# A change to a kernel

A Trainium2 kernel in Tile. Each change is traced through the code before it is run; then its result is given, and at the end why.

## The inputs

From the reference program:

~~~python
D_MODEL = 2048
BATCH = 1
SEQ = 256
DEPTH = 2
N_A = DEPTH // 2
N_B = DEPTH - N_A
N_HEADS = 16
HEAD_DIM = D_MODEL // N_HEADS
CONV_WIDTH = 3
D_FF = 4 * D_MODEL
BLOCK_Q = 128
NORM_EPS = 1e-6
kernel_name = "yoco_shortconv_stickbreaking_sandwich"
_drawn_inputs = setup_inputs
def setup_inputs(seed: int = 0) -> dict:
    key = jax.random.key(seed)
    ks = jax.random.split(key, 16)
    D = D_MODEL
    f32 = jnp.float32
    def nrm(k, shape, fan_in):
        return jax.random.normal(k, shape, f32) * (fan_in ** -0.5)
    def gain(k, shape):
        return 1.0 + 0.02 * jax.random.normal(k, shape, f32)
    return {
        "x": jax.random.normal(ks[0], (BATCH, SEQ, D), f32),
        "a_w_in": nrm(ks[1], (N_A, D, 3 * D), D),
        "a_conv_w": nrm(ks[2], (N_A, CONV_WIDTH, D), CONV_WIDTH),
        "a_w_out": nrm(ks[3], (N_A, D, D), D),
        "kv_norm_g": gain(ks[4], (D,)),
        "w_kv": nrm(ks[5], (D, 2 * D), D),
        "b_w_q": nrm(ks[6], (N_B, D, D), D),
        "b_w_o": nrm(ks[7], (N_B, D, D), D),
        "mix_pre_g": gain(ks[8], (DEPTH, D)),
        "mix_post_g": gain(ks[9], (DEPTH, D)),
        "mlp_pre_g": gain(ks[10], (DEPTH, D)),
        "mlp_post_g": gain(ks[11], (DEPTH, D)),
        "mlp_w_up": nrm(ks[12], (DEPTH, D, D_FF), D),
        "mlp_w_down": nrm(ks[13], (DEPTH, D_FF, D), D_FF),
    }
def setup_inputs(seed=0):
    import zlib
    import numpy as np
    out = dict(_drawn_inputs(seed))
    spreads = {}
    factors = {'kv_norm_g': 17.354, 'mix_post_g': 2.961, 'mlp_pre_g': 3.238, 'mlp_post_g': 3.686}
    for name, (base, spread) in spreads.items():
        noise = np.random.default_rng([zlib.crc32(name.encode()), seed]).standard_normal(out[name].shape)
        drawn = base * np.exp(spread * noise) if base else spread * noise
        out[name] = __import__('jax').numpy.asarray(drawn.astype(out[name].dtype))
    for name, factor in factors.items():
        out[name] = (out[name] * factor).astype(out[name].dtype)
    return out
~~~

## The kernel

This version passes the check below. Parts that the changes do not touch are left out, as marked.

~~~python
import numpy as np
import concourse.bass as bass
import concourse.tile as tile
from concourse import mybir
from concourse._compat import with_exitstack
F32 = mybir.dt.float32
F32R = mybir.dt.float32r
AF = mybir.ActivationFunctionType
ALU = mybir.AluOpType
P = 128
D = 2048
T = 256
NB = T // P
# ... lines 14 to 17 left out
LEAD = 6
CH = 8
CW = CH * P
HALF = CW // 2
EDGE = 4
# ... lines 23 to 31 stand in the diff
G_MIX0, G_KV, G_MIX1, G_C0, G_C1, G_C2, G_MLP0, G_MLP1 = range(8)
NG = 8
B_POST0, B_MPOST0, B_POST1, B_MPOST1 = range(4)
class Buf:
    def __init__(self, cls, shape, dt, name, bank=None):
        self.cls, self.shape, self.dt, self.name, self.bank = cls, shape, dt, name, bank
        self.slot = self.tile = self.home = None
        self.writes, self.reads, self.users, self.owner = [], [], [], None
    def col(self, a=0, b=None):
        b = self.shape[1] if b is None else b
        return View(self, [(a, b)], lambda t: t[:, a:b])
    def view(self, spans, ap):
        return View(self, spans, ap)
class View:
    def __init__(self, buf, spans, ap):
        self.buf, self.spans, self.ap = buf, spans, ap
    def w(self):
        return self.ap(self.buf.tile)
    def r(self):
        t = self.ap(self.buf.tile)
        return t.bitcast(F32) if self.buf.dt == F32R else t
    def as3(self, pattern, **sizes):
        return View(self.buf, self.spans, lambda t: self.ap(t).rearrange(pattern, **sizes))
    def bc(self, n):
        return View(self.buf, self.spans, lambda t: self.ap(t).unsqueeze(1).to_broadcast([P, n, self.spans[0][1] - self.spans[0][0]]))
    def on(self, f):
        return View(self.buf, self.spans, lambda t: f(self.ap(t)))
# ... lines 59 to 65 stand in the diff
    def __init__(self, slots):
        self.slots = slots
        self.tasks = []
        self.clock = 0.0
        self.banks = [None] * 8
        self.fifo = {c: [] for c in slots}
# ... lines 72 to 77 stand in the diff
        t.start = t.end = None
        for v in reads:
            b = v.buf
# ... lines 81 to 83 left out
            if not b.home:
                b.reads += [(p, q, t) for p, q in v.spans]
            b.users.append(t)
        for b in own:
# ... lines 88 to 93 stand in the diff
                for p, q in v.spans:
                    for a, z, w in b.writes + b.reads:
                        if a < q and p < z:
                            t.preds.add(w)
            for p, q in v.spans:
                b.writes = [e for e in b.writes if not (p <= e[0] and e[1] <= q)]
                b.reads = [e for e in b.reads if not (p <= e[0] and e[1] <= q)]
                b.writes.append((p, q, t))
# ... lines 102 to 111 stand in the diff
        return t
    def _own(self, b, t):
        b.owner = t
        t.allocs.append(b)
        if b.bank is not None:
            old = self.banks[b.bank]
            if old is not None:
                t.preds.update(old.users)
            self.banks[b.bank] = b
        elif b.cls is not None:
            self.fifo[b.cls].append(b)
    def place(self):
        tasks, sem = self.tasks, self.SEM
        for t in reversed(tasks):
            d = t.ideal if t.eng == "PE" and not t.side else (t.due if t.due is not None else t.ideal + 25.0)
# ... lines 127 to 133 stand in the diff
        for t in tasks:
            for b in t.allocs:
                live[b] = len(set(b.users))
        turn = {c: 0 for c in self.slots}
        ready = {e: [] for e in ("PE", "DVE", "ACT", "SP", "POOL")}
# ... lines 139 to 149 left out
        table = None
        def slot_time(t):
# ... lines 152 to 158 left out
            at = 0.0
            for c, n in need.items():
                if len(free[c]) < n:
# ... lines 162 to 167 stand in the diff
                if e == "PE":
                    cands = [t for t in lst if t.side]
                    if nxt < len(main) and main[nxt].left == 0:
# ... lines 171 to 221 left out
            for x in t.succs:
                x.left -= 1
                lat = sem if x.eng != e or t.kb else 0.0
                if x.eng == "PE" and x.side:
# ... lines 226 to 239 stand in the diff
                if not live[b] and b.bank is None and b.cls is not None:
                    free[b.cls].append((last_use[b] + sem, b.slot))
# ... lines 242 to 255 left out
def seven(stage, i, q, j):
    if stage == "up":
        return UP_SEVEN if (q, j) != (0, 0) else ()
# ... lines 259 to 266 stand in the diff
    nc = tc.nc
    ctx.enter_context(tc.manual_schedule(engines=None))
    const = ctx.enter_context(tc.tile_pool(name="const", bufs=1))
    pages = ctx.enter_context(tc.tile_pool(name="pages", bufs=1))
    psum = ctx.enter_context(tc.tile_pool(name="ps", bufs=1, space=bass.MemoryType.PSUM))
    plan = Plan(SLOTS)
    def home(shape, dt, name):
        b = Buf(None, shape, dt, name)
        b.home = True
        b.tile = const.tile(shape, dt, name=name)
        return b
    def page(cls, shape, dt, name):
        return Buf(cls, shape, dt, name)
    def bank(i, name):
        return Buf("ps", [P, 512], F32, name, bank=i)
# ... lines 282 to 284 left out
    ones = home([P, P], F32, "ones")
    later = home([P, P], F32, "later")
    causal = home([P, P], F32, "causal")
# ... lines 288 to 293 stand in the diff
    used = [0]
    def g(i, k):
        return gv.view([(i * KD + k, i * KD + k + 1)], lambda t: t[:, i, k : k + 1])
# ... lines 297 to 300 left out
    def sub(v, a, b):
        lo = v.spans[0][0]
        return v.buf.col(lo + a, lo + b)
# ... lines 304 to 311 left out
    def act(out_, in_, func, scale=1.0, bias=0.0, accum=None, **kw):
# ... lines 313 to 322 left out
    def tt(out_, a, b, op, **kw):
        return plan.task(
            "DVE", dve(width(out_)), lambda: nc.vector.tensor_tensor(out_.w(), a.r(), b.r(), op=op),
            [a, b], [out_], **kw
        )
    def stt(out_, a, s, b, op0, op1, **kw):
        return plan.task(
            "DVE", dve(width(out_)) + 0.06,
            lambda: nc.vector.scalar_tensor_tensor(out_.w(), a.r(), val(s), b.r(), op0=op0, op1=op1),
            vs(a, s, b), [out_], **kw
        )
    def ts(out_, a, s0, s1, op0, op1=None, **kw):
        def fn():
            more = {"op1": op1} if op1 is not None else {}
            nc.vector.tensor_scalar(out_.w(), a.r(), val(s0), val(s1), op0=op0, **more)
        return plan.task("DVE", dve(width(out_), False), fn, vs(a, s0, s1), [out_], **kw)
# ... lines 339 to 342 left out
    def load(out_, src, **kw):
        return plan.task("SP", 0.06, lambda: nc.sync.dma_start(out_.w(), src), [], [out_], kb=width(out_) * 0.5, **kw)
    def load_add(out_, src, **kw):
        return plan.task(
            "POOL", 1.2, lambda: nc.gpsimd.dma_start(out_.w(), src, accum_op=ALU.add), [out_], [out_],
            kb=width(out_), **kw
        )
    def store(dst, v, **kw):
        return plan.task("SP", 0.06, lambda: nc.sync.dma_start(dst, v.r()), [v], [], kb=width(v) * 0.5, **kw)
    def mm(out_, lhsT, rhs, dur, start=True, stop=True, side=False, skip=False, **kw):
        return plan.task(
            "PE", dur,
# ... lines 355 to 368 stand in the diff
    once("DVE", 0.1, lambda: nc.vector.memset(eps.tile[:], EPS), [eps.col()])
    once("DVE", 0.2, lambda: nc.vector.memset(mean.tile[:], 1.0 / D), [mean.col()])
# ... lines 371 to 382 left out
    def lower(lo, raw, hi, gain=None):
# ... lines 384 to 387 left out
    def raw_page(name):
        return page("raw", [P, CW], F32, name)
    def split(raw, name, a=0, b=CW, parts=1, gains=None):
        hi, lo = page("hi", [P, CW], F32R, "h" + name), page("lo", [P, CW], F32R, "l" + name)
        n = (b - a) // parts
        for j in range(parts):
            c = (a + j * n, a + (j + 1) * n)
            gain = gains[j] if gains else None
            act(hi.col(*c), raw.col(*c), AF.Copy, scale=1.0 if gain is None else gain)
            lower(lo.col(*c), raw.col(*c), hi.col(*c), gain)
        return hi, lo
    def chunk(w, c, name, parts=1, gains=None):
        raw = raw_page("r" + name)
# ... lines 401 to 403 left out
        return split(raw, name, parts=parts, gains=gains)
# ... lines 405 to 408 left out
    def blk(X, k, i, b):
        o = at4(k % 4, i, b)
        return X[k // 4].view([(o, o + P)], lambda t: t[:, k % 4, i, b, :])
    def both(X, k, i):
        o = at4(k % 4, i)
        return X[k // 4].view([(o, o + NB * P)], lambda t: t[:, k % 4, i, :, :])
# ... lines 415 to 454 stand in the diff
                nc.tensor.matmul(
                    ps.w(), a.w(), w.w(), start=first and j == 0, stop=last and j == 2, skip_group_check=skip
                )
        plan.task("PE", PROD, fn, [xh, xl, hi, lo] + ([] if first else [ps]), [ps])
    class Group:
        def __init__(self, name, w, base, n, X, banks, evict, ks=1, gains=None, XS=None, sevens=(), seeds=None, qbanks=None, start=None):
# ... lines 461 to 464 left out
        def acc(self, b, c):
            if (b, c) not in self.ps:
                self.ps[b, c] = bank(self.banks[b][c], f"acc{b}{c}")
                if self.seeds is not None:
                    act(self.ps[b, c].col(), self.seeds[b][c], AF.Copy)
                    self.begun.add((b, c))
            return self.ps[b, c]
# ... lines 472 to 481 left out
        def half(self, b, c, i, last):
            hi, lo = self.parts(i)
            ps = self.acc(b, c)
            for k in range(self.ks):
                a = (k if self.ks == 2 else c) * HALF
                kk = i * self.ks + k
                product(
                    ps.col(), blk(self.X, kk, 0, b), blk(self.X, kk, 1, b), hi.col(a, a + HALF), lo.col(a, a + HALF),
                    self.first((b, c)), last and k == self.ks - 1, self.seeds is not None or bool(self.sevens),
                )
        def unit(self, b, i, last=False):
            for c in range(len(self.banks[b])):
# ... lines 494 to 517 stand in the diff
            def s(f):
                return form(self.XS, j, 0, f), form(self.XS, j, 1, f)
            def q(i):
                if i not in self.qs:
                    self.qs[i] = bank(self.qbanks[i], f"q{i}")
                return self.qs[i].col()
            def prod(ps, key, xs, part, half):
                hi, lo = part
                c = slice(half * HALF, (half + 1) * HALF)
# ... lines 527 to 541 stand in the diff
            lastseven = [j for j in order if j in self.sevens][-1]
            for b in range(NB):
# ... lines 544 to 570 left out
        def finish(self, b, c):
            self.evict(b, c, self.ps.pop((b, c)).col())
# ... lines 573 to 602 left out
    def run(groups, enter=False, leave=False):
# ... lines 604 to 612 left out
        for gr, i in units[first:last]:
            if i == 0 and gr.start is not None:
                gr.start()
            for b in range(NB):
                gr.unit(b, i, i == gr.n - 1)
            if i == gr.n - 1:
                for b, c in gr.order_out():
# ... lines 620 to 630 stand in the diff
        def __init__(self, name, post, src, dst, gain=None, tbanks=(0, 1), sevens=(), last=False, then=None):
            self.name, self.src, self.dst, self.gain, self.tbanks, self.sevens, self.last = name, src, dst, gain, tbanks, sevens, last
            self.post_row, self.turn, self.then = post, 0, then
            self.ss = [small(4) for _ in range(NB)]
            self.bias = [small() for _ in range(NB)]
            self.r = [small() for _ in range(NB)]
# ... lines 637 to 654 stand in the diff
            if scale is None:
                tt(mg.col(), ps, gp, ALU.mult, soon=1.0)
# ... lines 657 to 665 left out
        def finish(self, b):
# ... lines 667 to 669 left out
            for c in range(4):
                h = self.cols(self.h[b], c)
                stt(h, self.mg[b][c].col(), r, h, ALU.mult, ALU.add, soon=2.0 + c)
                if self.last:
                    store(rows512(self.dst, b, c), h, soon=3.0 + c)
# ... lines 675 to 712 stand in the diff
            r = self.hs[b]
            if self.gain is None:
                act(r, sub(s, 0, 1), AF.Sqrt, bias=eps.col(), scale=1.0 / D)
# ... lines 716 to 719 left out
    def convolution():
        rot = {"i": -1}
# ... lines 722 to 738 stand in the diff
        w = ws["in"]
        def load_x(q):
# ... lines 741 to 765 left out
        def enter(k):
            xp, gain = xpair[k // 2].col(k % 2 * T, (k % 2 + 1) * T).as3("p (b t) -> p b t", b=NB), g(G_MIX0, k)
# ... lines 768 to 778 left out
        def statistics():
            tt(acc.col(0, T), acc.col(0, T), acc.col(T, 2 * T), ALU.add)
            ps = bank(LEAD - 1, "ms")
            mm(ps.col(0, T), mean.col(), acc.col(0, T), 0.44)
            act(rstd, ps.col(0, T), AF.Sqrt, bias=eps.col())
            recip(rstd)
# ... lines 785 to 791 stand in the diff
            v = vring()
            tt(sub(v, 2, T + 2), sx, rstd2, ALU.mult)
            c = convs()
# ... lines 795 to 801 left out
            src = sb.as3("p (b t) -> p b t", b=NB)
# ... lines 803 to 806 left out
        pss = [next_bank("lead") for _ in range(LEAD)]
# ... lines 808 to 818 left out
        for i in range(LEAD // 3, KD):
            new = []
# ... lines 821 to 832 left out
    y = convolution()
    SETS = ([[0, 1], [2, 3]], [[4, 5], [6, 7]])
# ... lines 835 to 841 stand in the diff
        return SETS[s], qset(1 - s)
# ... lines 843 to 849 stand in the diff
                    n = 2 * j + c
                    if add is None:
                        st = page("c2", [P, 512], F32, "relu")
                        act(st.col(), ps, AF.Relu, soon=1.5)
                        st = st.col()
                    else:
# ... lines 856 to 862 stand in the diff
                    else:
                        act(r.col(), tr.col(), AF.Relu, soon=4.0)
# ... lines 865 to 867 left out
                    src = r.col().as3("p (k t) -> p k t", k=4)
                    act(piece(hid, n, 0, b), src, AF.Copy, soon=9.0)
                    tt(piece(hid, n, 1, b), src, piece(hid, n, 0, b), ALU.subtract, soon=10.0)
                    raws[b] = r
# ... lines 872 to 878 stand in the diff
                gr = Group(
                    f"u{i}{q}{j}", ws[f"up{i}{q}"], j * KD, KD, before.X, banks, up_evict(j, banks),
                    XS=before.XS, sevens=seven("up", i, q, j), qbanks=qb,
                )
                run([gr], enter=(q, j) == (0, 0))
            def down_evict(j):
                def evict(b, c, ps, add=None, op=None):
# ... lines 886 to 890 left out
                    to = part[j][b][c].col()
# ... lines 892 to 898 left out
            for j in range(2):
                banks, qb = next_set()
                seeds = None if q == 0 else [[part[j][b][c].col() for c in range(2)] for b in range(NB)]
                gr = Group(
                    f"d{i}{q}{j}", ws[f"dn{i}{q}"], j * KD, KD, hid, banks, down_evict(j),
                    XS=hidS, sevens=seven("dn", i, q, j), seeds=seeds, qbanks=qb,
# ... lines 905 to 911 stand in the diff
    def sublayer(norms, j):
        return lambda b, c, ps: norms.post(b, 2 * j + c, ps)
    mix0 = Norms("mix0", B_POST0, x, hs, gain=G_MLP0, sevens=UP_SEVEN)
    kv = Norms("kv", B_MPOST0, hs, hs)
    mix1 = Norms("mix1", B_POST1, hs, hs, gain=G_MLP1, sevens=UP_SEVEN)
    end = Norms("end", B_MPOST1, hs, out, last=True)
    def two_groups(name, w, X, norms):
        grs = []
# ... lines 920 to 926 stand in the diff
    run(outs, leave=True)
    mlp(0, mix0, kv)
    W3 = T + P
# ... lines 930 to 933 left out
    def abank(name):
        kind = "z" if name == "z" else "other"
        rot[kind] += 1
        return bank((4 if kind == "z" else 6) + rot[kind] % 2, name)
    A = {}
    chain = [None]
    def tabled(t):
        if chain[0] is not None and chain[0] not in t.preds:
            t.preds.add(chain[0])
            chain[0].succs.append(t)
        chain[0] = t
# ... lines 945 to 967 stand in the diff
            [(lo, lo + P), (lo + 2 * P, lo + 3 * P)],
            lambda t: t[:, lo : lo + W3].rearrange("p (a b) -> p a b", b=P)[:, 0:3:2, :],
        )
    cc = causal.view([(0, P)], lambda t: t[:].unsqueeze(1).to_broadcast([P, 2, P]))
    def scores(hd):
        z = bank(4 + hd % 2, "z")
        def fn():
            nc.tensor.matmul(z.tile[:, :T], kview(hd, 0, P).w(), qview(hd, 0, T).w(), start=True, stop=True)
# ... lines 976 to 999 stand in the diff
        def fn():
            nc.tensor.matmul(ex.tile[:], later_r.tile[:], first.w(), start=True, stop=False)
            nc.tensor.matmul(
                ex.tile[:].rearrange("p (a t) -> p a t", a=2)[:, :, P:], ones_r.tile[:],
                second.w().rearrange("p (a t) -> p a t", a=2), start=False, stop=True,
            )
# ... lines 1006 to 1018 stand in the diff
            nc.tensor.matmul(ot.tile[:, P:T], vv[1].w(), sub(a, T, W3).w(), start=False, stop=True)
        plan.task("PE", 0.68, fn, [a] + vv, [ot.col(0, T)], side=True)
# ... lines 1021 to 1041 stand in the diff
                then()
        return evict
    def slots(j):
# ... lines 1045 to 1047 left out
        for p in (a, b):
# ... lines 1049 to 1054 left out
            if p and p - 1 < NH // 4:
                for hd in pair(p - 1):
                    mixed(hd)
# ... lines 1058 to 1063 stand in the diff
    def values(j):
        banks = [[0, 1], [2, 3]] if j else [[4, 5], [6, 7]]
        return Group(f"v{j}", ws[f"v{j}"], 0, KD, kv.X, banks, lambda b, c, ps: keep_v(b, 2 * j + c, ps), gains=k_gains(G_KV, 1))
    groups = [values(0)]
    for j in range(4):
        for i, (kind, scale) in enumerate((("k", lambda b: kv.hs[b]), ("q", lambda b: rq[b]))):
            n = 2 * j + i
            banks = [[(2 * n + b) % 4] for b in range(NB)]
# ... lines 1072 to 1076 left out
    groups[1].start = to_attention
    groups.append(values(1))
# ... lines 1079 to 1088 stand in the diff
    mlp(1, mix1, end)
    plan.settle()
    plan.place()
    table = [None]
# ... lines 1093 to 1110 left out
    ks, ns = zip(*order)
# ... lines 1112 to 1115 left out
def banded(w, cols=CW, sevens=None):
# ... lines 1117 to 1120 left out
    for gi, pairs in enumerate(sevens or ()):
# ... lines 1122 to 1127 left out
def kernel(**inputs):
# ... lines 1129 to 1141 left out
    rows = [a["mix_post_g"][0], a["mlp_post_g"][0], a["mix_post_g"][1], a["mlp_post_g"][1]]
# ... lines 1143 to 1160 left out
    ap = {
        k: nc.dram_tensor(k, v.shape, _mybir.dt.from_np(v.dtype), kind="ExternalInput").ap()
        for k, v in arrays.items()
    }
    hs = nc.dram_tensor("hs", (T, D), _mybir.dt.float32, kind="Internal").ap()
# ... lines 1166 to 1172 left out
~~~

## The check

Each version is built for the chip and then run in the instruction-level simulator with its race detector on. The run must end, and the outputs must be finite and agree with the reference within bounds. A version can fail by a data race, a semaphore race, a deadlock, NaN or inf, wrong values, a read of memory that it has not written, or a refusal by the build. The simulator fills memory that was never written with NaN and refuses most reads of bytes that still belong to an earlier tile. Tile gives a tile its slot at its first write; tiles of one tag take their slots in the order in which the code first writes them, while other ready work may be reordered; a deadlock over slots is found when the kernel is built. The race detector takes semaphore waits and drains, with what follows from them, as order. Queue order serves between TensorE's matmuls and transposes, except in the row-tile case below; on another engine it does not order a compute instruction's write after an earlier compute instruction's read, whatever the distance. It also counts as data races, when nothing orders them, two engines on one PSUM bank and 32-partition quadrant, reads included; two matmuls from different row tiles of one tiling mode into one bank and quadrant; and two Pool instructions in which different Q7 cores both read or both write the same 16 partitions, the cores being counted from each operand's start partition. A wait on an engine's compute instruction covers its earlier compute instructions. Most reads of SBUF or PSUM bytes last written under another tensor's name are refused, padding included.

## Change 1, to the kernel above

~~~diff
--- before.py
+++ after.py
@@ -23,9 +23,10 @@
 FIRST = 2
 QUARTERS = FF // D
 PAIRS = KD // 2
-SLOTS = {"raw": 6, "hi": 6, "lo": 6, "x8": 12, "c2": 15}
+SLOTS = {"raw": 8, "r2": 2, "hi": 6, "lo": 6, "x8": 8, "x4": 6, "c2": 14}
 DMA_US = 0.0034
 PROD = 0.681
+LATER = 14.0
 TABLES = {AF.Sqrt: "sqrt_and_others", AF.Exp: "exp_and_others", AF.Ln: "natural_log"}
 IN_N = [j * KD + i for i in range(KD) for j in range(3)]
 IN_ORDER = [(k, n) for k in range(KD) for n in IN_N[:LEAD]] + [(k, n) for n in IN_N[LEAD:] for k in range(KD)]
@@ -59,7 +60,7 @@
 class Task:
     __slots__ = (
         "eng", "dur", "fn", "preds", "succs", "left", "est", "deadline", "allocs", "frees", "start", "end",
-        "seq", "kb", "table", "side", "due", "ideal",
+        "seq", "kb", "table", "side", "due", "ideal", "begun", "heirs",
     )
 class Plan:
     SEM = 0.18
@@ -72,6 +73,7 @@
     def task(self, eng, dur, fn, reads=(), writes=(), side=False, soon=None, kb=0.0, table=None, own=(), after=()):
         t = Task()
         t.eng, t.dur, t.fn, t.seq = eng, dur, fn, len(self.tasks)
+        t.begun, t.heirs = set(), []
         t.preds, t.succs, t.allocs, t.kb, t.table, t.side = set(after), [], [], kb, table, side
         t.due = self.clock + soon if soon is not None else None
         t.ideal = self.clock
@@ -88,6 +90,8 @@
             self._own(b, t)
         for v in writes:
             b = v.buf
+            if b.home and b.name == "dump":
+                continue
             if b.owner is None:
                 self._own(b, t)
             else:
@@ -102,10 +106,14 @@
             b.users.append(t)
         for v in (*reads, *writes):
             if v.buf.owner.__class__ is Task:
-                t.preds.add(v.buf.owner)
+                t.begun.add(v.buf.owner)
         t.preds.discard(t)
+        t.begun -= t.preds
+        t.begun.discard(t)
         for p in t.preds:
             p.succs.append(t)
+        for p in t.begun:
+            p.heirs.append(t)
         self.tasks.append(t)
         if eng == "PE":
             self.clock += dur
@@ -127,7 +135,7 @@
             for s in t.succs:
                 d = min(d, s.deadline - t.dur - sem)
             t.deadline = d
-            t.left = len(t.preds)
+            t.left = len(t.preds) + len(t.begun)
             t.est = 0.0
         free = {c: [(0.0, i) for i in range(n)] for c, n in self.slots.items()}
         live = {}
@@ -162,6 +170,14 @@
                     return None
                 at = max(at, free[c][n - 1][0])
             return at
+        def free_to_go(x):
+            lst = ready[x.eng]
+            i = len(lst)
+            if x.eng == "SP":
+                i = 0
+                while i < len(lst) and lst[i].deadline <= x.deadline:
+                    i += 1
+            lst.insert(i, x)
         while done < len(tasks):
             best = None
             for e, lst in ready.items():
@@ -226,14 +242,12 @@
                     lat += 0.35
                 x.est = max(x.est, t.end + lat)
                 if x.left == 0:
-                    lst = ready[x.eng]
-                    if x.eng == "SP":
-                        i = 0
-                        while i < len(lst) and lst[i].deadline <= x.deadline:
-                            i += 1
-                        lst.insert(i, x)
-                    else:
-                        lst.append(x)
+                    free_to_go(x)
+            for x in t.heirs:
+                x.left -= 1
+                x.est = max(x.est, s + 0.01)
+                if x.left == 0:
+                    free_to_go(x)
             for b in t.frees:
                 live[b] -= 1
                 last_use[b] = max(last_use.get(b, 0.0), t.end)
@@ -259,8 +273,8 @@
     if stage == "dn":
         return DN_SEVEN if (q, j) != (QUARTERS - 1, 1) else ()
     return ()
-UP_SEVEN = ()
-DN_SEVEN = ()
+UP_SEVEN = (0, 1, 2)
+DN_SEVEN = (0, 1, 2)
 SUMS_BY_DMA = ()
 @with_exitstack
 def trunk(ctx, tc, x, xT, vecs, rows, ws, hs, out):
@@ -288,6 +302,7 @@
     ident = home([P, P], F32, "ident")
     later_r = home([P, P], F32R, "later_r")
     ones_r = home([P, P], F32R, "ones_r")
+    dump = home([P, 512], F32, "dump")
     stats = home([P, 256], F32, "stats")
     stats.home = False
     stats.owner = True
@@ -355,14 +370,15 @@
             lambda: nc.tensor.matmul(out_.w(), lhsT.w(), rhs.w(), start=start, stop=stop, skip_group_check=skip),
             [lhsT, rhs] + ([] if start else [out_]), [out_], side=side, **kw
         )
-    def transposes(ps, src, n=4):
+    def transposes(tos, srcs):
         def fn():
-            for j in range(n):
+            for j, (to, src) in enumerate(zip(tos, srcs)):
                 nc.tensor.matmul(
-                    ps.w()[:, j * P : (j + 1) * P], src.r()[:, j * P : (j + 1) * P], ident.tile[:],
-                    is_transpose=True, start=j == 0, stop=True, skip_group_check=True,
+                    to.w(), src.r(), ident.tile[:], is_transpose=True, start=j == 0, stop=True, skip_group_check=True
                 )
-        return plan.task("PE", 0.109 * n, fn, [src, ident.col()], [ps], side=True)
+        return plan.task("PE", 0.109 * len(tos), fn, srcs + [ident.col()], tos, side=True)
+    def transposed(to, src):
+        transposes([to.col(j * P, (j + 1) * P) for j in range(4)], [sub(src, j * P, (j + 1) * P) for j in range(4)])
     def once(eng, dur, fn, writes, reads=()):
         return plan.task(eng, dur, fn, reads, writes)
     plan.task("ACT", 0.1, lambda: nc.scalar.dma_start(gv.tile[:], vecs.rearrange("p (g k) -> p g k", g=NG)), [], [gv.view([(0, NG * KD)], None)])
@@ -415,40 +431,31 @@
     def piece(X, c, i, b):
         return X[c].view([(at4(k, i, b), at4(k, i, b) + P) for k in range(4)], lambda t: t[:, :, i, b, :])
     FORM = {"s2": 0, "s4": 1, "s3": 2, "s1": 3}
-    def forms_tile(name):
-        return page("x8", [P, 2, 2, 4, P], F32R, name)
     def form(XS, j, i, f):
-        p, f = j % 2, FORM[f]
-        o = ((p * 2 + i) * 4 + f) * P
-        return XS[j // 2].view([(o, o + P)], lambda t: t[:, p, i, f, :])
-    def make_forms(XS, c, pairs, r0, r1, name):
+        o = (i * 4 + FORM[f]) * P
+        return XS[j].view([(o, o + P)], lambda t: t[:, i, FORM[f], :])
+    def make_forms(XS, pairs, r0, r1, name):
+        lo, n = pairs[0] % 2, len(pairs)
         def part(r, k):
-            lo = (pairs[0] % 2) * 2
-            n = len(pairs)
             return r.view(
-                [((lo + 2 * p + k) * P, (lo + 2 * p + k + 1) * P) for p in range(n)],
-                lambda t: t.rearrange("p (q k t) -> p q k t", k=2, t=P)[:, lo // 2 : lo // 2 + n, k, :],
+                [((lo + p) * 2 * P + k * P, (lo + p) * 2 * P + (k + 1) * P) for p in range(n)],
+                lambda t: t.rearrange("p (q k t) -> p q k t", k=2, t=P)[:, lo : lo + n, k, :],
             )
         a11, a12, a21, a22 = part(r0, 0), part(r0, 1), part(r1, 0), part(r1, 1)
         tt(a22, a21, a22, ALU.subtract)
         tt(a21, a21, a11, ALU.subtract)
         tt(a11, a11, a22, ALU.subtract)
         tt(a12, a12, a11, ALU.subtract)
-        XS[c] = forms_tile(name)
-        for r, f in ((r0, 0), (r1, 2)):
-            lo, n = pairs[0] % 2, len(pairs)
-            src = r.view(
-                [(lo * 2 * P, (lo + n) * 2 * P)], lambda t: t.rearrange("p (q k t) -> p q k t", k=2, t=P)[:, lo : lo + n]
-            )
-            hi, lw = [
-                XS[c].view(
-                    [(((lo + p) * 2 + i) * 4 * P + f * P, ((lo + p) * 2 + i) * 4 * P + (f + 2) * P) for p in range(n)],
-                    lambda t, i=i: t[:, lo : lo + n, i, f : f + 2, :],
-                )
-                for i in range(2)
-            ]
-            act(hi, src, AF.Copy)
-            tt(lw, src, hi, ALU.subtract)
+        for j in pairs:
+            XS[j] = page("x4", [P, 2, 4, P], F32R, f"{name}{j}")
+            for r, f in ((r0, 0), (r1, 2)):
+                src = r.col(j % 2 * 2 * P, (j % 2 + 1) * 2 * P).as3("p (k t) -> p k t", k=2)
+                hi, lw = [
+                    XS[j].view([((i * 4 + f) * P, (i * 4 + f + 2) * P)], lambda t, i=i, f=f: t[:, i, f : f + 2, :])
+                    for i in range(2)
+                ]
+                act(hi, src, AF.Copy)
+                tt(lw, src, hi, ALU.subtract)
     def product(ps, xh, xl, hi, lo, first, last, skip):
         def fn():
             for j, (a, w) in enumerate(((xh, hi), (xh, lo), (xl, hi))):
@@ -494,24 +501,21 @@
                 self.half(b, c, i, last)
         def seven(self, j, last):
             w, base = self.w, self.base + 2 * j
-            r0, r1, r2, r3 = [raw_page(f"r{self.name}{j}{z}") for z in "abcd"]
-            by_dma = j in SUMS_BY_DMA
-            load(r0.col(), w[base], own=(r0, r1, r2, r3))
-            if by_dma:
-                load(r1.col(0, HALF), w[base + 1][:, :HALF])
-                load(
-                    r2.view([(0, CW)], lambda t: t.rearrange("p (a n) -> p a n", a=2)),
-                    w[base + 1][:, HALF:].unsqueeze(1).to_broadcast([P, 2, HALF]),
-                )
-                load_add(r2.col(), w[base])
+            r0, r1, r2 = [raw_page(f"r{self.name}{j}{z}") for z in "abc"]
+            r3 = page("r2", [P, HALF], F32, f"r{self.name}{j}d")
+            load(r0.col(), w[base], own=(r0, r1, r2))
+            load(r1.col(), w[base + 1])
+            b11, b22, b21, b12 = r0.col(0, HALF), r0.col(HALF, CW), r1.col(0, HALF), r1.col(HALF, CW)
+            t1, t2, t3, t4 = r2.col(0, HALF), r2.col(HALF, CW), b12, r3.col()
+            if j in SUMS_BY_DMA:
+                load(t1, w[base + 1][:, HALF:])
+                load_add(t1, w[base][:, :HALF])
+                load_add(t3, w[base][:, HALF:])
             else:
-                load(r1.col(), w[base + 1])
-                tt(
-                    r2.view([(0, CW)], lambda t: t.rearrange("p (a n) -> p a n", a=2)),
-                    r1.col(HALF, CW).bc(2), r0.view([(0, CW)], lambda t: t.rearrange("p (a n) -> p a n", a=2)), ALU.add,
-                )
-            tt(r3.col(0, HALF), r2.col(0, HALF), r0.col(HALF, CW), ALU.add)
-            tt(r3.col(HALF, CW), r3.col(0, HALF), r1.col(0, HALF), ALU.add)
+                tt(t1, b12, b11, ALU.add)
+                tt(t3, b12, b22, ALU.add)
+            tt(t2, t1, b22, ALU.add)
+            tt(t4, t2, b21, ALU.add)
             X, k = self.X, 2 * j
             def a(b, q):
                 return blk(X, k + q, 0, b), blk(X, k + q, 1, b)
@@ -527,15 +531,15 @@
                 product(ps, *xs, hi.col(c.start, c.stop), lo.col(c.start, c.stop), self.first(key), last, True)
             x2 = split(r2, f"{self.name}{j}c")
             prod(q(5), "q5", s("s1"), x2, 0)
-            prod(q(7), "q7", s("s3"), x2, 1)
+            prod(q(6), "q6", s("s2"), x2, 1)
             x0 = split(r0, f"{self.name}{j}a")
             prod(q(1), "q1", a(0, 0), x0, 0)
             prod(self.acc(0, 1).col(), (0, 1), s("s4"), x0, 1)
-            x3 = split(r3, f"{self.name}{j}d")
-            prod(q(6), "q6", s("s2"), x3, 0)
-            prod(self.acc(1, 0).col(), (1, 0), a(1, 1), x3, 1)
-            x1 = split(r1, f"{self.name}{j}b", 0, HALF)
+            x1 = split(r1, f"{self.name}{j}b")
+            prod(q(7), "q7", s("s3"), x1, 1)
             prod(self.acc(0, 0).col(), (0, 0), a(0, 1), x1, 0)
+            x3 = split(r3, f"{self.name}{j}d", 0, HALF)
+            prod(self.acc(1, 0).col(), (1, 0), a(1, 1), x3, 0)
         def mixed(self):
             order = turns(self.sevens, PAIRS)
             self.qs = {}
@@ -620,11 +624,14 @@
                     gr.finish(b, c)
         if leave:
             gr = groups[-1]
-            for b in range(NB):
-                for c in range(2):
-                    for i in range(gr.n - EDGE, gr.n):
-                        gr.half(b, c, i, i == gr.n - 1)
-                    gr.finish(b, c)
+            for c in range(2):
+                for i in range(gr.n - EDGE, gr.n):
+                    gr.half(0, c, i, i == gr.n - 1)
+                gr.finish(0, c)
+            for i in range(gr.n - EDGE, gr.n):
+                gr.unit(1, i, i == gr.n - 1)
+            for c in range(2):
+                gr.finish(1, c)
     def rows512(ap, b, c):
         return ap[b * P : (b + 1) * P, c * 512 : (c + 1) * 512]
     class Norms:
@@ -637,18 +644,19 @@
             self.sq = [small(4) for _ in range(NB)]
             self.hs = [small() for _ in range(NB)]
             self.mg = [[None] * 4 for _ in range(NB)]
-            self.X, self.XS, self.raw = [None] * 4, [None] * 4, {}
+            self.X, self.XS, self.raw, self.tr = [None] * 4, {}, {}, {}
             self.h = None
         def prepare(self):
-            self.gpost = page("x8", [P, D], F32, "gpost")
-            load(self.gpost.col(), rows[self.post_row])
-            self.h = [page("x8", [P, D], F32, f"hh{b}") for b in range(NB)]
+            self.gpost = [page("x4", [P, CW], F32, "gpost") for _ in range(2)]
+            for z, t in enumerate(self.gpost):
+                load(t.col(), rows[self.post_row][:, z * CW : (z + 1) * CW])
+            self.h = [[page("x4", [P, CW], F32, f"hh{b}{z}") for z in range(2)] for b in range(NB)]
             for b in range(NB):
-                load(self.h[b].col(), self.src[b * P : (b + 1) * P, :])
+                for z, t in enumerate(self.h[b]):
+                    load(t.col(), self.src[b * P : (b + 1) * P, z * CW : (z + 1) * CW])
         def cols(self, t, c):
-            return t.col(c * 512, (c + 1) * 512)
+            return t[c // 2].col(c % 2 * 512, (c % 2 + 1) * 512)
         def post(self, b, c, ps, scale=None):
-            dump = page("c2", [P, 512], F32, "dump")
             mg = self.mg[b][c] = page("c2", [P, 512], F32, "mg")
             act(dump.col(), ps, AF.Square, scale=1.0 if scale is None else scale, accum=sub(self.ss[b], c, c + 1), soon=1.0)
             gp = self.cols(self.gpost, c)
@@ -675,38 +683,63 @@
                 else:
                     self.enter(b, c, h)
             if not self.last:
-                store(self.dst[b * P : (b + 1) * P, :], self.h[b].col(), soon=25.0)
+                for z, t in enumerate(self.h[b]):
+                    store(self.dst[b * P : (b + 1) * P, z * CW : (z + 1) * CW], t.col(), soon=25.0)
                 self.squares(b)
                 if b == NB - 1:
                     for c in sorted({j // 2 for j in self.sevens}):
-                        make_forms(self.XS, c, [j for j in self.sevens if j // 2 == c], self.raw[0, c], self.raw[1, c], "us")
+                        make_forms(self.XS, [j for j in self.sevens if j // 2 == c], self.raw[0, c], self.raw[1, c], "us")
         def enter(self, b, c, h):
             if self.X[c] is None:
                 self.X[c] = operand(f"u{c}")
-            ps = bank(self.tbanks[self.turn % len(self.tbanks)], "tr")
-            self.turn += 1
-            transposes(ps.col(), h)
             if any(j // 2 == c for j in self.sevens):
                 self.raw[b, c] = page("c2", [P, 512], F32, "uraw")
-            if self.gain is None:
-                src = ps.col().as3("p (k t) -> p k t", k=4)
-                act(piece(self.X, c, 0, b), src, AF.Copy)
-                tt(piece(self.X, c, 1, b), src, piece(self.X, c, 0, b), ALU.subtract)
+            def new():
+                self.turn += 1
+                return bank(self.tbanks[(self.turn - 1) % len(self.tbanks)], "tr")
+            def turned(k, src, bs):
+                wide = len(bs) == NB
+                hi, lw = [both(self.X, k, i) if wide else blk(self.X, k, i, bs[0]) for i in range(2)]
+                src = src.as3("p (b t) -> p b t", b=NB) if wide else src
+                gain = g(self.gain, k)
+                act(hi, src, AF.Copy, scale=gain)
+                stt(lw, src, gain, hi, ALU.mult, ALU.subtract)
+            def raw(k, src, b):
+                if (b, c) in self.raw and k // 2 in self.sevens:
+                    act(self.raw[b, c].col(k % 4 * P, (k % 4 + 1) * P), src, AF.Copy, scale=g(self.gain, k), soon=20.0)
+            ks = range(4 * c, 4 * c + 4)
+            if c == 0 or self.gain is None:
+                ps = new()
+                transposes([ps.col(j * P, (j + 1) * P) for j in range(4)], [sub(h, j * P, (j + 1) * P) for j in range(4)])
+                if self.gain is None:
+                    src = ps.col().as3("p (k t) -> p k t", k=4)
+                    act(piece(self.X, c, 0, b), src, AF.Copy)
+                    tt(piece(self.X, c, 1, b), src, piece(self.X, c, 0, b), ALU.subtract)
+                    return
+                for k in ks:
+                    turned(k, ps.col(k % 4 * P, (k % 4 + 1) * P), (b,))
+                for k in ks:
+                    raw(k, ps.col(k % 4 * P, (k % 4 + 1) * P), b)
                 return
-            for k in range(4 * c, 4 * c + 4):
-                j = k % 4
-                src, gain = ps.col(j * P, (j + 1) * P), g(self.gain, k)
-                act(blk(self.X, k, 0, b), src, AF.Copy, scale=gain)
-                stt(blk(self.X, k, 1, b), src, gain, blk(self.X, k, 0, b), ALU.mult, ALU.subtract)
-            if (b, c) in self.raw:
-                for k in range(4 * c, 4 * c + 4):
-                    if k // 2 in self.sevens:
-                        j = k % 4
-                        act(self.raw[b, c].col(j * P, (j + 1) * P), ps.col(j * P, (j + 1) * P), AF.Copy, scale=g(self.gain, k), soon=4.0)
+            if b == 0:
+                self.wait = getattr(self, "wait", {})
+                self.wait[c] = h
+                return
+            pss = [new(), new()]
+            for z in range(2):
+                transposes(
+                    [pss[z].col((m * NB + e) * P, (m * NB + e + 1) * P) for m in range(2) for e in range(NB)],
+                    [sub((self.wait[c], h)[e], (2 * z + m) * P, (2 * z + m + 1) * P) for m in range(2) for e in range(NB)],
+                )
+                for m in range(2):
+                    turned(4 * c + 2 * z + m, pss[z].col(m * NB * P, (m + 1) * NB * P), (0, 1))
+            for k in ks:
+                for e in range(NB):
+                    o = (k % 2 * NB + e) * P
+                    raw(k, pss[k % 4 // 2].col(o, o + P), e)
         def squares(self, b):
             s = self.sq[b]
             for c in range(4):
-                dump = page("c2", [P, 512], F32, "dump")
                 act(dump.col(), self.cols(self.h[b], c), AF.Square, accum=sub(s, c, c + 1), soon=25.0)
             tt(sub(s, 0, 2), sub(s, 0, 2), sub(s, 2, 4), ALU.add)
             tt(sub(s, 0, 1), sub(s, 0, 1), sub(s, 1, 2), ALU.add)
@@ -722,17 +755,17 @@
         def next_bank(name):
             rot["i"] += 1
             return bank(rot["i"] % 8, name)
-        store_a, store_b, store_c = [page("x8", [P, D], F32, f"tmp{z}") for z in "abc"]
-        def ring(buf, base, n, cols):
+        stores = [page("x4", [P, CW], F32, f"tmp{z}") for z in range(5)]
+        def ring(places):
             at = {"i": -1}
             def take():
                 at["i"] += 1
-                o = base + at["i"] % n * cols
-                return buf.col(o, o + cols)
+                return places[at["i"] % len(places)]
             return take
-        sums, halves = ring(store_a, 0, LEAD + 2, T), ring(store_b, 0, 3, T)
-        convs, vring = ring(store_b, 3 * T, 2, T), ring(store_c, 0, 2, T + 2)
-        rstd, rstd2 = store_b.col(5 * T, 6 * T), store_b.col(6 * T, 7 * T)
+        quarter = [stores[z].col(q * T, (q + 1) * T) for z in range(4) for q in range(4)]
+        vplaces = [stores[4].col(z * (T + 2), (z + 1) * (T + 2)) for z in range(2)]
+        sums, halves, convs, vring = ring(quarter[:8]), ring(quarter[8:11]), ring(quarter[11:13]), ring(vplaces)
+        rstd, rstd2 = quarter[13], quarter[14]
         u = [operand(f"u{c}") for c in range(4)]
         acc = page("c2", [P, 2 * T], F32, "sumsq")
         xpair, wsplit = {}, {}
@@ -785,7 +818,7 @@
             tt(rstd2, rstd, rstd, ALU.mult)
             state["scale"] = True
         for o in (0, T + 2):
-            v = store_c.col(o, o + 2)
+            v = stores[4].col(o, o + 2)
             plan.task("DVE", 0.1, lambda v=v: nc.vector.memset(v.w(), 0.0), [], [v])
         def conv_tile(i, sx, sc, sb):
             tt(sx, sx, sc, ALU.mult)
@@ -835,7 +868,7 @@
     def qset(s):
         (a, b), (c, d) = SETS[s]
         return {5: a, 7: b, 1: c, 6: d}
-    side = {"set": 0}
+    side = {"set": 1}
     def next_set():
         s = side["set"]
         side["set"] = 1 - s
@@ -843,7 +876,7 @@
     def mlp(i, before, after):
         part = [[[None] * 2 for _ in range(NB)] for _ in range(2)]
         for q in range(QUARTERS):
-            hid, hidS, raws = [None] * 4, [None] * 4, {}
+            hid, hidS, raws = [None] * 4, {}, {}
             dn_sevens = sorted({p for j in range(2) for p in seven("dn", i, q, j)})
             def up_evict(j, banks):
                 def evict(b, c, ps, add=None, op=None):
@@ -856,7 +889,7 @@
                         st = add
                         tt(st, ps, add, op, soon=1.5)
                     tr = bank(banks[b][c], "tr")
-                    transposes(tr.col(), st)
+                    transposed(tr, st)
                     r = page("c2", [P, 512], F32, "hid")
                     if add is None:
                         act(r.col(), tr.col(), AF.Square, soon=4.0)
@@ -872,7 +905,7 @@
                     if b == NB - 1:
                         pairs = [p for p in dn_sevens if p // 2 == n]
                         if pairs:
-                            make_forms(hidS, n, pairs, raws[0], raws[1], "hs")
+                            make_forms(hidS, pairs, raws[0], raws[1], "hs")
                 return evict
             for j in range(2):
                 banks, qb = next_set()
@@ -905,7 +938,7 @@
                 )
                 leave = (q, j) == (QUARTERS - 1, 1)
                 if leave:
-                    after.tbanks = [SETS[side["set"]][b][c] for b in range(2) for c in range(2)]
+                    after.tbanks = [banks[b][c] for b in range(NB) for c in range(2)]
                 if q == QUARTERS - 1 and j == 0:
                     after.prepare()
                 run([gr], leave=leave)
@@ -920,7 +953,7 @@
         for j in range(2):
             banks, _ = next_set()
             grs.append(Group(f"{name}{j}", w, j * KD, KD, X, banks, sublayer(norms, j)))
-        norms.tbanks = [SETS[side["set"]][b][c] for b in range(2) for c in range(2)]
+        norms.tbanks = [banks[b][c] for b in range(NB) for c in range(2)]
         return grs
     outs = two_groups("o", ws["out"], y, mix0)
     outs[0].start = mix0.prepare
@@ -945,23 +978,22 @@
         return t
     def to_attention():
         masks()
-        A["k"] = page("x8", [P, D], F32, "kT")
-        A["q"] = page("x8", [P, D], F32, "qT")
-        A["l"] = page("x8", [P, D], F32, "lb")
+        A["k"] = [page("x4", [P, CW], F32, "kT") for _ in range(2)]
+        A["q"] = page("x4", [P, CW], F32, "qT")
+        A["l"] = [page("x4", [P, CW], F32, "lb") for _ in range(3)] + [page("c2", [P, 512], F32, "lb") for _ in range(2)]
         A["g"] = page("x8", [P, D], F32R, "gone")
-        A["l2"] = [page("c2", [P, 512], F32, "lb") for _ in range(3)]
+        A["t"], A["m"] = [page("c2", [P, 512], F32, z) for z in ("tk", "lm")]
         for b in range(NB):
             r = small()
             ts(r, kv.hs[b], float(P) ** -0.5, None, ALU.mult)
             rq.append(r)
     def kview(hd, a, b):
-        o0 = (hd // 4) % 2 * 4 * T + hd % 4 * T
-        return A["k"].col(o0 + a, o0 + b)
+        return A["k"][(hd // 4) % 2].col(hd % 4 * T + a, hd % 4 * T + b)
     def qview(hd, a, b):
         return A["q"].col(hd % 4 * T + a, hd % 4 * T + b)
     def lb(hd):
         i = hd % 8
-        return A["l"].col(i * W3, (i + 1) * W3) if i < 5 else A["l2"][i - 5].col(0, W3)
+        return A["l"][i // 2].col(i % 2 * W3, (i % 2 + 1) * W3) if i < 6 else A["l"][i - 3].col(0, W3)
     def diagonal(v_):
         lo = v_.spans[0][0]
         return v_.buf.view(
@@ -976,24 +1008,24 @@
             nc.tensor.matmul(z.tile[:, T:W3], kview(hd, P, T).w(), qview(hd, P, T).w(), start=True, stop=True)
         plan.task("PE", 0.68, fn, [kview(hd, 0, T), qview(hd, 0, T)], [z.col(0, W3)], side=True)
         e = lb(hd)
-        act(e, z.col(0, W3), AF.Abs, soon=2.0)
-        tabled(act(e, e, AF.Exp, scale=-1.0, soon=3.0))
+        act(e, z.col(0, W3), AF.Abs, soon=LATER + 2.0)
+        tabled(act(e, e, AF.Exp, scale=-1.0, soon=LATER + 3.0))
         logs[hd] = z, e
     def log_sigmoids(hds):
         for hd in hds:
             z, e = logs[hd]
             zz = z.col(0, W3)
-            tabled(act(e, e, AF.Ln, bias=1.0, soon=4.0))
-            stt(e, zz, 0.0, e, ALU.min, ALU.subtract, soon=5.0)
-            lm = A["q"].col(3 * 512, 3 * 512 + W3)
-            tt(lm, e, zz, ALU.subtract, soon=6.0)
-            tt(diagonal(lm), diagonal(lm), cc, ALU.mult, soon=7.0)
+            tabled(act(e, e, AF.Ln, bias=1.0, soon=LATER + 4.0))
+            stt(e, zz, 0.0, e, ALU.min, ALU.subtract, soon=LATER + 5.0)
+            lm = A["m"].col(0, W3)
+            tt(lm, e, zz, ALU.subtract, soon=LATER + 6.0)
+            tt(diagonal(lm), diagonal(lm), cc, ALU.mult, soon=LATER + 7.0)
             f0 = hd % 2 * 512
             first, second = A["g"].col(f0, f0 + 512), A["g"].col(1024 + f0, 1024 + f0 + T)
             gone[hd] = first, second
             for part, src, n in ((first, sub(lm, 0, T), T), (second, sub(lm, T, W3), P)):
-                act(sub(part, 0, n), src, AF.Copy, soon=8.0)
-                tt(sub(part, n, 2 * n), src, sub(part, 0, n), ALU.subtract, soon=9.0)
+                act(sub(part, 0, n), src, AF.Copy, soon=LATER + 8.0)
+                tt(sub(part, n, 2 * n), src, sub(part, 0, n), ALU.subtract, soon=LATER + 9.0)
     def weights(hd):
         e, (first, second) = logs[hd][1], gone.pop(hd)
         ex, ey = abank("ex"), abank("ey")
@@ -1006,13 +1038,13 @@
             nc.tensor.matmul(ey.tile[:, :T], later_r.tile[:], second.w(), start=True, stop=True)
         plan.task("PE", 0.5, fn, [first, second, later_r.col(), ones_r.col()], [ex.col(), ey.col(0, T)], side=True)
         for a in range(2):
-            tt(sub(e, 0, T), sub(e, 0, T), ex.col(a * T, (a + 1) * T), ALU.add, soon=2.0)
-            tt(sub(e, T, W3), sub(e, T, W3), ey.col(a * P, (a + 1) * P), ALU.add, soon=3.0)
-        tabled(act(e, e, AF.Exp, soon=4.0))
-        tt(diagonal(e), diagonal(e), cc, ALU.mult, soon=5.0)
-    def mixed(hd):
+            tt(sub(e, 0, T), sub(e, 0, T), ex.col(a * T, (a + 1) * T), ALU.add, soon=LATER + 2.0)
+            tt(sub(e, T, W3), sub(e, T, W3), ey.col(a * P, (a + 1) * P), ALU.add, soon=LATER + 3.0)
+        tabled(act(e, e, AF.Exp, soon=LATER + 4.0))
+        tt(diagonal(e), diagonal(e), cc, ALU.mult, soon=LATER + 5.0)
+    def mixed(hd, at=None):
         a = logs.pop(hd)[1]
-        ot = abank("o")
+        ot = abank("o") if at is None else bank(at, "o")
         vv = [v[b][hd // 4].col(hd % 4 * P, (hd % 4 + 1) * P) for b in range(NB)]
         def fn():
             nc.tensor.matmul(ot.tile[:, :T], vv[0].w(), sub(a, 0, T).w(), start=True, stop=False)
@@ -1021,21 +1053,23 @@
         if o[hd // 4] is None:
             o[hd // 4] = operand("o4")
         src = ot.col(0, T).as3("p (b t) -> p b t", b=NB)
-        act(both(o, hd, 0), src, AF.Copy, soon=2.0)
-        tt(both(o, hd, 1), src, both(o, hd, 0), ALU.subtract, soon=3.0)
+        act(both(o, hd, 0), src, AF.Copy, soon=LATER + 2.0)
+        tt(both(o, hd, 1), src, both(o, hd, 0), ALU.subtract, soon=LATER + 3.0)
     def keep_v(b, c, ps):
         v[b][c] = page("c2", [P, 512], F32, "v")
-        act(v[b][c].col(), ps, AF.Copy, scale=kv.hs[b], soon=2.0)
+        if b == 0 or c < 2:
+            act(v[b][c].col(), ps, AF.Copy, scale=kv.hs[b], soon=2.0)
+        else:
+            ts(v[b][c].col(), ps, kv.hs[b], None, ALU.mult, soon=2.0)
     def heads_of(j, kind, scale, then=None):
         def evict(b, c, ps):
-            t = A["q"].col(2 * 512, 3 * 512)
+            t = A["t"].col()
             act(t, ps, AF.Copy, scale=scale(b), soon=1.0)
             tr = abank("tr")
-            transposes(tr.col(), t)
-            base = (j % 2 * 4 * T) if kind == "k" else 0
-            to = A[kind].view(
-                [(base + m * T + b * P, base + m * T + (b + 1) * P) for m in range(4)],
-                lambda s: s[:, base : base + 4 * T].rearrange("p (k t) -> p k t", k=4)[:, :, b * P : (b + 1) * P],
+            transposed(tr, t)
+            to = (A["k"][j % 2] if kind == "k" else A["q"]).view(
+                [(m * T + b * P, m * T + (b + 1) * P) for m in range(4)],
+                lambda s: s[:, :].rearrange("p (k t) -> p k t", k=4)[:, :, b * P : (b + 1) * P],
             )
             copy(to, tr.col().as3("p (k t) -> p k t", k=4), soon=2.5)
             if b == 1 and then:
@@ -1058,6 +1092,7 @@
         if j == 3:
             for hd in pair(b):
                 weights(hd)
+            tabled(plan.task("ACT", 0.05, lambda: None, table=TABLES[AF.Sqrt]))
             A["rest"] = [hd for p in range(NH // 4, NH // 2) for hd in pair(p)]
     def k_gains(i, tiles):
         return lambda c: [g(i, (c * tiles + m) % KD) for m in range(tiles)]
@@ -1079,10 +1114,10 @@
     def keep_v1(b, c, ps):
         keep_v(b, 2 + c, ps)
         if (b, c) == (1, 1):
-            for hd in A["rest"]:
-                mixed(hd)
+            for n, hd in enumerate(A["rest"]):
+                mixed(hd, 4 + n % 4)
     groups[-1].evict = keep_v1
-    side["set"] = 1
+    side["set"] = 0
     wos = two_groups("wo", ws["wo"], o, mix1)
     wos[0].start = mix1.prepare
     run(groups + wos, enter=True, leave=True)
~~~

### Trace

**1. Hunks in order.**
- `SLOTS`: raw 8, new r2 (2), x8 12→8, new x4 (6), c2 14. `LATER` added.
- `Task`/`Plan`: `begun`/`heirs`. A task that shares a page with its owner task now only has to follow the owner's start. Writes to the home tile `dump` are not tracked. `free_to_go` added.
- `UP_SEVEN`, `DN_SEVEN` go from `()` to `(0, 1, 2)`, so the seven-product path becomes live.
- `dump` is a const tile [P,512]; `transposes` takes lists.
- Forms pages become x4, one per pair. `seven` reuses r1 for t3 and puts t4 in an r2 page.
- `run(leave=True)`: row block 0 is finished for both c, then block 1 runs as units.
- `Norms`: gpost and h in x4 halves; `enter` rewritten.
- Convolution scratch moves to five x4 pages.
- `side["set"]` starts flipped; `after.tbanks` and `norms.tbanks` become the banks of the group just run.
- Attention: k, q, l, t, m pages; `LATER` on deadlines; `mixed(hd, 4 + n % 4)`; a table-only ACT task.

**2. Does SBUF still fit?** In KiB: raw 32, r2 4, hi 24, lo 24, x8 64, x4 24, c2 28, which sum to 200 = 204800 bytes. Homes: six [P,P] printed tiles 3072, dump 2048, stats 1024, gv (8·16·4) 512, mean 512 if [P,P], eps 32 padded. That is 7200 bytes, so 212000 in all. The limit is about 208 KiB, about 212,800. It fits by about 800 bytes, provided the three omitted lines 282–284 hold only gv, eps and mean.

**3. Is the new seven algebra equal to the old?** r0 = (b11, b22), r1 = (b21, b12). Old: t1 = b12+b11, t3 = b12+b22, t2 = t1+b22, t4 = t2+b21. New `tt(t1, b12, b11)` reads b12 before `tt(t3, b12, b22)` overwrites it; then t2 and t4 follow. Products: q5 = s1·t1, q6 = s2·t2 (r2 half 1), q1 = a11·b11, acc01 = s4·b22, q7 = s3·t3 (r1 half 1), acc00 = a12·b21, acc10 = a22·t4. Same seven pairs.
Forms: s1 = a21−a22, s2 = a11−s1, s4 = a12−s2. Then s2·t2 − a11·b11 + s1·t1 + s4·b22 reduces to a11·b12 + a12·b22, a valid output. The signs applied at eviction are in left-out lines.

**4. Does x8 = 8 starve?** Convolution: u 4 and y 4. MLP: X 4 and hid 4; the next quarter's hid follows the previous down products. Attention: kv.X 4, gone 1, o[0] and o[1] before `keep_v1`, making 7; o[2] and o[3] come from `A["rest"]` at the last values eviction, when kv.X is finished. Closes by count.

**5. Does x4 = 6 starve?** `prepare` takes gpost 2 and h 4 = 6. mix0.XS 3 and hidS 3 = 6. Attention k 2, q 1, l 3 = 6. At q=3, `prepare` gets three pages after the last up group and three after down j=0's sevens, because down j=1 has no sevens; its evictions are the first to need the last three. As each phase fills all six slots, kv's h must be stored before all six attention pages exist, so `mix1.prepare` cannot load `hs` early either.

**6. `dump` untracked.** Its only writers are `act(dump.col(), ...)` calls on ACT, and nothing reads it. No cross-engine hazard.

**7. `begun`.** A reader or writer of another part of a page must start after the owner's start (`max(x.est, s + 0.01)`), so the page has its slot. Overlapping accesses still add full `preds`. Closed by those lines.

**8. Are the transposes' banks really idle?** `after.tbanks = [banks[b][c] for b in range(NB) for c in range(2)]`. Formerly it was the opposite set. For mlp 0, groups alternate: two out groups (sets 1, 0), then up and down in pairs, so the last down group has set 0: tbanks = [0, 1, 2, 3], and its accumulators are acc00=0, acc01=1, acc10=2, acc11=3.

By hand through the new leave: the main loop has run units 0..11 for both b, so acc10 and acc11 are already open in banks 2 and 3. Then `gr.half(0, c, ...)` and `gr.finish(0, c)` for c = 0, 1 evict through `norms.post(0, 2)` and `post(0, 3)`. Only afterwards does `gr.unit(1, i, ...)` add the last four chunks to banks 2 and 3.

**9. Who is in `enter` before `unit(1)` is planned?** No printed line calls `Norms.finish`; mlp after `run([gr], leave=leave)` and `run` itself have none. So the call sits in left-out lines 657–665 of `post`, where block 0's four sums are complete at c = 3. The rewritten `enter` agrees: `if b == 0: self.wait[c] = h; return` expects block 0 first.

For mix0 and mix1 (with gain), b = 0 takes one bank, tbanks[0], whose accumulator is finished. The remaining seven turns come at b = 1, after both accumulators closed. Safe.

kv is `Norms("kv", B_MPOST0, hs, hs)`, gain None. The branch `if c == 0 or self.gain is None` calls `new()` for each c. So for b = 0, turns 0..3 give banks 0, 1, 2, 3. Turns 2 and 3 take the banks of acc10 and acc11, each lacking four products and its eviction.

**10. Does the plan order them?** `_own` does `t.preds.update(old.users)` with the users recorded so far, that is, chunks up to 11 and their seeds; then `self.banks[b.bank] = b`. The later `unit(1)` products find acc10 through `self.ps[b, c]`; its owner is set, so `_own` is not called again and no edge leads to or from the tr buffer. Nothing places the transpose after acc10's last read.

**11. Could timing hide it?** Remaining block-1 work is 4 units × 2 halves × 0.681 ≈ 5.4 µs, plus about 1 µs of eviction. Block 0's h for c = 2 needs a Square, sums, a root and three stt operations, roughly 5 µs; the c = 3 transpose is near 6 µs. The transposes are `side=True` tasks slipped between main products. Landing before acc10's or acc11's last access is likely, not certain.

**12. What happens then?** The buffers are separate `Buf` objects made into tiles at emission; the line creating them is left out. With one slot per bank (`bufs=1`), the tr tile's first write waits for the accumulator's release, which waits for its last product and eviction. Those products lie later in the same PE order. That is a cycle over slots, found at the build. Were the banks plain shared tiles, `start=j == 0` of the transpose would clear and overwrite the partial sums and the result would be wrong values: the Trainium skill's PSUM page says `first_mm` clears the written bits of the whole bank on those quadrants.

**13. Rest.** `mixed(hd, 4 + n % 4)` rotates banks 4–7 through `_own`, after the values(1) evictions listed as users. `ts(... kv.hs[b] ...)` reads PSUM as its one tensor input, legal on VectorE.

**14. Weighing.** Algebra and space close. The strongest fault is kv's block-0 transposes claiming banks 2 and 3 while block 1 still accumulates there. It is hidden only if left-out lines defer `finish(0)` or the schedule places the transposes late. Slot deadlock at the build is expected first, wrong values second.

Verdict before the run: it deadlocks (chance of passing: 35 in 100).

### Result

The version deadlocked.

~~~text
DeadlockException: Deadlock detected!
Tile tr_9293 (needed by I-9294, InstMatmult from kernel.py::376) is waiting for a slot of tag 'b2' of pool 'ps' (bufs=1); all of that tag's slots are held by acc10_8905.
Tile rv012_9360 (needed by I-9361, InstDMACopy from kernel.py::359) is waiting for a slot of tag 'raw7' of pool 'pages' (bufs=1); all of that tag's slots are held by rv04_9139.
If the tiles on a line above must be live at the same time, raise bufs= for their tag or give some of them another tag.
  line 1202, in kernel: with _tile.TileContext(nc) as tc:
~~~

## Trying a fix

Steps 9 and 10 found this. tr_9293, written at line 376, needs bank b2 while acc10_8905 is open there. The raw7 wait of rv012_9360 on rv04_9139 is likely queued behind it. Block 0 needs a rotation over block 0's two closed banks only.

~~~diff
--- before.py
+++ after.py
@@ -697,5 +697,5 @@
             def new():
                 self.turn += 1
-                return bank(self.tbanks[(self.turn - 1) % len(self.tbanks)], "tr")
+                return bank(self.tbanks[(self.turn - 1) % (2 if b == 0 else len(self.tbanks))], "tr")
             def turned(k, src, bs):
                 wide = len(bs) == NB
~~~

The four block-0 transposes of kv now take banks 0, 1, 0, 1, whose accumulators are already evicted, and each reuse gains edges from all recorded users. Block 1 starts at turn 4 and uses all four banks after acc10 and acc11 close. No space is added. The main risk is a second fault behind this one: the raw7 wait may be its own cycle, or a race or wrong value in the newly live seven-product path may now show. Chance of passing: 64 in 100.

The patched version passed the check.

The run confirms that keeping `kv`'s block 0 to two banks ends the deadlock, and with it the raw7 wait; the patched version was not run on a chip. The patch cures the fault for the check. It gives up four separate banks there: the third and fourth transposes wait for the copies out of the first two. The two `tbanks` assignments, taking the other set again, are another place to mend; that was not tried.

## Why change 1 failed

The rule comes from the message and `_own`: a bank's tag has one slot, and a new owner gains edges only from `old.users` recorded when it is planned. Unless an edge is added by other means, a bank may therefore be claimed only once every access of its accumulator has been planned. Before the change `tbanks` came from `SETS[side["set"]]`, the set that the running group's accumulators do not use, so the order of the tail did not matter.

On a chip. The build stops while the instructions are being ordered, so no program exists and nothing reaches a chip.

The trace in hindsight. Steps 8 to 10 decided it: `tbanks` [0, 1, 2, 3], `kv`'s third turn in bank 2, and `old.users` recorded too early.

Step 13 is false in "after the values(1) evictions listed as users". values(1) has banks `[[0, 1], [2, 3]]`; the buffers that hold banks 4 to 7 between values(0) and these are the z, ex, ey, tr and o buffers.

Step 1 is wrong in "the group just run": both `tbanks` assignments come before the `run` call for that group, and block 0 claims its banks inside that call.

Step 5 is false in "each phase fills all six slots": the convolution takes `range(5)`, five x4 pages.

Step 9 rested on left-out lines for the call of `finish`, step 11 on guessed times, step 12 on a guess at one slot per bank. The message confirms that last guess. The wrong-values alternative was not run. Space, left open in step 2, is settled by the patched version, which keeps the same `SLOTS`.

To carry over. When a change hands a running group's own PSUM banks to the next stage and reorders its tail, list for each bank the accesses planned after the new owner claims it; dependencies copied from users recorded so far miss them.
